# A change to a kernel

A Trainium2 kernel in Tile. Each change is traced through the code before it is run; then its result is given, and at the end why.

## The inputs

From the reference program:

~~~python
D_MODEL = 1024
BATCH = 1
SEQ = 512
DEPTH = 1
PLE_DIM = 256
BRANCH_WIDTH = 512
N_BRANCH = 3
SSM_WIDTH = BRANCH_WIDTH
SSM_GROUP = 16
SSM_GROUPS = SSM_WIDTH // SSM_GROUP
SSM_STATE = 64
DT_MIN = 1e-3
DT_MAX = 1e-1
CONV_WIDTH = BRANCH_WIDTH
CONV_TAPS = 3
HEAD_DIM = 64
N_Q_HEADS = BRANCH_WIDTH // HEAD_DIM
N_KV_HEADS = 2
GQA_GROUP = N_Q_HEADS // N_KV_HEADS
ATTN_WIDTH = N_Q_HEADS * HEAD_DIM
KV_WIDTH = N_KV_HEADS * HEAD_DIM
WINDOW = 128
BLOCK = WINDOW
ATTN_SCALE = 1.0 / math.sqrt(HEAD_DIM)
REL_BUCKETS = 32
REL_MAX_DIST = 128
FFN_HIDDEN = -(-8 * D_MODEL // (3 * 256)) * 256
RMS_EPS = 1e-6
IN_SIZES = (SSM_WIDTH, CONV_WIDTH, CONV_WIDTH, CONV_WIDTH, ATTN_WIDTH, KV_WIDTH, KV_WIDTH, N_BRANCH * D_MODEL)
IN_WIDTH = SSM_WIDTH + 3 * CONV_WIDTH + ATTN_WIDTH + 2 * KV_WIDTH + N_BRANCH * D_MODEL
kernel_name = "hybrid_s5_shortconv_swa_gated_trunk"
~~~

## The kernel

This version passes the check below. Parts that the changes do not touch are left out, as marked.

~~~python
import math
from collections import deque
from contextlib import ExitStack
import concourse.bass as bass
import concourse.tile as tile
from concourse import mybir
from concourse._compat import with_exitstack
F32 = mybir.dt.float32
F32R = mybir.dt.float32r
I32 = mybir.dt.int32
AF = mybir.ActivationFunctionType
ALU = mybir.AluOpType
PSUM = bass.MemoryType.PSUM
DRAM = bass.MemoryType.DRAM
T = 512
D = 1024
KD = D // 128
FFN = 2816
# ... lines 19 to 24 stand in the diff
NORM_AT = (1, 3, 4, 9, 10)
MAGIC = 12582912.0
TWO_PI_DN = 6.28318500518798828125
INV_2PI = 1.0 / (2.0 * math.pi)
PI_C1 = 6.28125
PI_C2 = 0.0019350051879882812
PI_C3 = 2.0 * math.pi - PI_C1 - PI_C2
# ... lines 32 to 43 stand in the diff
    c[:, C_ID:C_ID + 128] = np.eye(128, dtype=np.float32)
    dist = np.arange(384) - 127
    ok = (dist >= 0) & (dist < 128)
    dc = np.clip(dist, 0, 127)
    df = np.maximum(dc, 1).astype(np.float32)
    large = 16 + (np.log(df / np.float32(16)) / np.float32(math.log(8.0)) * np.float32(16)).astype(np.int32)
    bucket = np.where(dc < 16, dc, np.minimum(large, 31))
    for e in range(384):
        if ok[e]:
# ... lines 53 to 62 stand in the diff
    c[:, C_HP] = np.float32(math.pi / 2)
    return c
@with_exitstack
def hybrid_trunk_kernel(
    ctx: ExitStack,
    tc: tile.TileContext,
    x, p, rel_bias, norm_mix, w_in, lam_re, lam_im, b_re, b_im, c_re, c_im, ssm_d, log_dt,
    w_glu, conv_w, sinks, w_branch, w_out, norm_ffn, w_ffn_in, w_ffn_out, norm_ple,
    w_ple_gate, w_ple_proj, norm_final, cst_in, out,
):
    nc = tc.nc
    pe, act, dve, pool, sp = nc.tensor, nc.scalar, nc.vector, nc.gpsimd, nc.sync
    x2 = x[0]
    out2 = out[0]
    ctx.enter_context(tc.manual_schedule())
    def open_pool(stack, name, bufs=1, **kw):
        return stack.enter_context(tc.tile_pool(name=name, bufs=bufs, **kw))
    const = open_pool(ctx, "const")
# ... lines 81 to 85 left out
    dram = open_pool(ctx, "dram", space=DRAM)
# ... lines 87 to 90 left out
    def ps_t():
        return pst.tile([128, 512], F32, tag="t", name="t")
    cst = const.tile([128, C_N], F32, tag="cst", name="cst")
    ident = cst[:, C_ID:C_ID + 128]
    nhalf = const.tile([128, 1], F32, tag="nhalf", name="nhalf")
    pool.memset(nhalf, -0.5)
    def ccol(i, n=1):
        return cst[:, i:i + n]
    halves = []
    slabs = []
    def add_slab(ap, k, n, axis):
        s = len(slabs)
        slabs.append(dict(ap=ap, k=k, n=n, raw=None))
        cnt = 2 if k * n == 2048 else 1
        for i in range(cnt):
            halves.append(dict(s=s, i=i, cnt=cnt, axis=axis, hl=None))
# ... lines 107 to 112 left out
    def add_gate(r, pair):
        c0 = 2816 + r * 1024 + pair * 256
        add_slab(kn(W_IN[:, c0:c0 + 256]), 8, 256, "n")
# ... lines 116 to 136 left out
    for h0, hn in CHUNKS:
        for j in range(h0, h0 + hn, 2):
            for ab in range(2):
                c0 = ab * FFN + j * 128
                add_slab(kn(w_ffn_in[0][:, c0:c0 + 256]), 8, 256, "n")
# ... lines 142 to 150 left out
    state = dict(pump=0, delay=False, split=0, load=0, next=0, top=3, slot=0, pools=[hla] * 4)
    def emit_load():
# ... lines 153 to 156 left out
        sp.dma_start(out=v, in_=s["ap"])
        s["raw"] = v
    def emit_split():
# ... lines 160 to 177 left out
        act.copy(out=hi, in_=src)
        todo = [lambda: dve.tensor_tensor(lo, src, hi.bitcast(F32), ALU.subtract)]
        h["hl"], h["low"] = (hi, lo), lambda: todo and todo.pop()()
        later(LAG, h["low"])
# ... lines 182 to 207 left out
    def split_ap(src, hi, lo):
        act.copy(out=hi, in_=src)
        later(2, lambda: dve.tensor_tensor(lo, src, hi.bitcast(F32), ALU.subtract))
    def mm3(ps, wh, wl, ah, al, first, last):
        pe.matmul(ps, wh, ah, start=first, stop=False)
        pe.matmul(ps, wh, al, start=False, stop=False)
        pe.matmul(ps, wl, ah, start=False, stop=last)
    peq = deque()
    fine = []
    def later(d, fn):
        if state["delay"]:
            due.setdefault(state["pump"] + d, []).append(fn)
        else:
            fn()
# ... lines 222 to 226 left out
    def pump(tick=True):
# ... lines 228 to 234 left out
        if peq:
            peq.popleft()()
        if len(peq) > 6:
            peq.popleft()()
    def flush():
        while peq:
            peq.popleft()()
    def gemm_T(ps, hl, m0, ah, al, kn_, t0=0, t1=T):
        hi, lo = hl
        for k in range(kn_):
            mm3(ps[:, t0:t1], hi[:, k, m0:m0 + 128], lo[:, k, m0:m0 + 128],
# ... lines 246 to 255 left out
    def drain():
        while bg or peq:
# ... lines 258 to 261 left out
    def rstd_of(xt, junk):
# ... lines 263 to 265 left out
        dve.tensor_scalar(ms, ss, 1.0 / D, EPS, ALU.mult, ALU.add)
# ... lines 267 to 269 left out
    def norm_a(np_, xt):
        xn = np_.tile([128, D], F32, tag="xn", name="xn")
        return xn, rstd_of(xt, xn)
    def norm_b(a, xt, gain):
        xn, rs = a
        dve.scalar_tensor_tensor(xn, xt, rs, gain, ALU.mult, ALU.mult)
        return xn
    def norm_post(xn, dh, dl, t, bs=(0, 1)):
        for b in bs:
            pt = ps_t()
            for k in range(4):
                pe.transpose(pt[:, k * 128:(k + 1) * 128], xn[:, (4 * b + k) * 128:(4 * b + k + 1) * 128], ident)
            v = pt.rearrange("p (k t) -> p k t", k=4)
            split_ap(v, dh[:, 4 * b:4 * b + 4, t * 128:(t + 1) * 128], dl[:, 4 * b:4 * b + 4, t * 128:(t + 1) * 128])
    def load_gain(v, pool_):
        g = pool_.tile([128, D], F32, tag="g", name="g")
        sp.dma_start(out=g, in_=v.partition_broadcast(128))
        return g
    def h_tiles():
        a = hpool.tile([128, KD, T], F32R, tag="h", name="h")
        b = hpool.tile([128, KD, T], F32R, tag="l", name="l")
        return a, b
# ... lines 292 to 302 stand in the diff
        xc = tp.tile(shp, F32, tag="e_xc", name="e_xc")
        tt = tp.tile(shp, F32, tag="e_tt", name="e_tt")
        nn = tp.tile(shp, F32, tag="e_n", name="e_n")
        r = tp.tile(shp, F32, tag="e_r", name="e_r")
        q = tp.tile(shp, F32, tag="e_q", name="e_q")
        sh = tp.tile(shp, I32, tag="e_sh", name="e_sh")
        m = MAGIC + 127.0
        dve.tensor_scalar(xc, xin, -87.0, 88.0, ALU.max, ALU.min)
        dve.tensor_scalar(tt, xc, 1.4426950408889634, m, ALU.mult, ALU.add)
        yield 1
        dve.tensor_scalar(nn, tt, -m, None, ALU.add)
        dve.tensor_scalar(sh, tt.bitcast(I32), 23, None, ALU.logical_shift_left)
        dve.scalar_tensor_tensor(r, nn, -0.693359375, xc, ALU.mult, ALU.add)
        yield 1
        dve.scalar_tensor_tensor(r, nn, 2.12194440e-4, r, ALU.mult, ALU.add)
        dve.tensor_scalar(q, r, 1.0 / 5040.0, 1.0 / 720.0, ALU.mult, ALU.add)
        yield 1
        dve.tensor_tensor(q, q, r, ALU.mult)
        for c in (1.0 / 120.0, 1.0 / 24.0, 1.0 / 6.0, 0.5, 1.0):
            dve.scalar_tensor_tensor(q, q, c, r, ALU.add, ALU.mult)
            if c != 0.5:
                yield 1
        dve.scalar_tensor_tensor(o, q, 1.0, sh.bitcast(F32), ALU.add, ALU.mult)
        yield 1
    def turns(t, n):
        dve.tensor_scalar(n, t, MAGIC, -MAGIC, ALU.add, ALU.add)
        yield 1
        dve.tensor_tensor(t, t, n, ALU.subtract)
        yield 1
        dve.scalar_tensor_tensor(n, t, -1.0, t, ALU.mult, ALU.max)
        yield 1
    def prep_gen(tp):
        vr = tp.tile([16, 128], F32, tag="vr", name="vr")
        sp.dma_start(out=vr[0:4], in_=ssm_d[0].rearrange("(a b) -> a b", b=128))
        sp.dma_start(out=vr[4:16], in_=conv_w[0].rearrange("k (a b) -> (k a) b", b=128))
        rb = tp.tile([64, 8], F32, tag="rb", name="rb")
        dve.memset(rb[32:64], 1.0)
        sp.dma_start(out=rb[0:32], in_=rel_bias)
        sp.dma_start(out=sink_b, in_=sinks[0].partition_broadcast(128))
        lam = tp.tile([32, 2, 2, 64], F32, tag="lam", name="lam")
        for i, l in enumerate((lam_re, lam_im)):
            for j in range(2):
                sp.dma_start(out=lam[:, i, j, :], in_=l[0])
        ldt = tp.tile([128, 32], F32, tag="ldt", name="ldt")
        sp.dma_start(out=ldt, in_=log_dt[0].partition_broadcast(128))
        bt = tp.tile([32, 2, 1024], F32, tag="bt", name="bt")
        sp.dma_start(out=bt[:, 0, :], in_=b_re[0].rearrange("g n p -> g (n p)"))
        sp.dma_start(out=bt[:, 1, :], in_=b_im[0].rearrange("g n p -> g (n p)"))
        ctt = tp.tile([128, 4, 2, 64], F32, tag="ctt", name="ctt")
        sp.dma_start(out=ctt[:, :, 0, :], in_=c_re[0].rearrange("(a g) p n -> (g p) a n", a=4))
        sp.dma_start(out=ctt[:, :, 1, :], in_=c_im[0].rearrange("(a g) p n -> (g p) a n", a=4))
        yield
        ps = ps_t()
        pe.transpose(ps[:, 0:16], vr, ident[0:16, 0:16])
        dve.tensor_copy(vecs, ps[:, 0:16])
        yield 1
        ps = ps_t()
        pe.matmul(ps[0:8, 0:384], rb[0:33], cst[0:33, C_OH:C_OH + 384], start=True, stop=True)
        bo = tp.tile([8, 384], F32, tag="bo", name="bo")
        dve.tensor_copy(bo, ps[0:8, 0:384])
        sp.dma_start(out=bi_d, in_=bo)
        yield 1
        ps = ps_t()
        for i in range(2):
            pe.transpose(ps[:, i * 32:(i + 1) * 32], lam[:, i].rearrange("g j n -> g (j n)"), ident[0:32, 0:32])
        lt = tp.tile([128, 2, 32], F32, tag="lt", name="lt")
        dve.tensor_copy(lt, ps[:, 0:64].rearrange("p (i g) -> p i g", i=2))
        yield 1
        ps = ps_t()
        bv = bt.rearrange("g i (n q) -> g i n q", q=16)
        for q in range(16):
            pe.transpose(ps[:, q * 32:(q + 1) * 32], bv[:, :, :, q].rearrange("g i n -> g (i n)"), ident[0:32, 0:32])
        S3 = [128, 32, 16]
        T1 = tp.tile(S3, F32, tag="T1", name="T1")
        T2 = tp.tile(S3, F32, tag="T2", name="T2")
        psv = ps.rearrange("p (q g) -> p g q", q=16)
        act.copy(out=T1, in_=psv)
        act.copy(out=T2[0:64], in_=psv[64:128])
        act.copy(out=T2[64:128], in_=psv[0:64])
        yield 1
        tabs = tp.tile([128, 4, 512], F32, tag="tabs", name="tabs")
        ps = ps_t()
        for a in range(4):
            pe.transpose(ps[:, a * 128:(a + 1) * 128], ctt[:, a].rearrange("p i n -> p (i n)"), ident)
        act.copy(out=tabs[0:64, 2], in_=ps[0:64])
# ... lines 388 to 391 left out
        yield from prep_fine(tp, lt, ldt, T1, T2, tabs)
    def prep_fine(tp, lt, ldt, T1, T2, tabs):
        LR, LI = lt[:, 0], lt[:, 1]
        S3 = [128, 32, 16]
        S = [128, 32]
        def small(n):
            return tp.tile(S, F32, tag=n, name=n)
        dt, lr, mag, ang = small("dt"), small("lr"), small("mag"), small("ang")
        yield from exp_small(tp, dt, ldt, S)
        dve.tensor_tensor(lr, LR, dt, ALU.mult)
        dve.tensor_tensor(ang, LI, dt, ALU.mult)
        yield 1
        yield from exp_small(tp, mag, lr, S)
        n1, f1 = small("n1"), small("f1")
        dve.tensor_scalar(n1, ang, INV_2PI, MAGIC, ALU.mult, ALU.add)
        dve.tensor_scalar(n1, n1, -MAGIC, None, ALU.add)
        yield 1
        dve.scalar_tensor_tensor(f1, n1, -PI_C1, ang, ALU.mult, ALU.add)
        dve.scalar_tensor_tensor(f1, n1, -PI_C2, f1, ALU.mult, ALU.add)
        yield 1
        dve.scalar_tensor_tensor(f1, n1, -PI_C3, f1, ALU.mult, ALU.add)
        dve.tensor_scalar(f1, f1, INV_2PI, 0.5, ALU.mult, ALU.min)
# ... lines 414 to 464 stand in the diff
        dve.tensor_tensor(den, den, t1, ALU.add)
        dve.reciprocal(den, den)
        yield 1
        dve.tensor_scalar(nr, a_re, -1.0, None, ALU.add)
        dve.tensor_tensor(cr, nr, LR, ALU.mult)
        yield 1
        dve.tensor_tensor(t1, a_im, LI, ALU.mult)
        dve.tensor_tensor(cr, cr, t1, ALU.add)
        yield 1
        dve.tensor_tensor(cr, cr, den, ALU.mult)
        dve.tensor_tensor(ci, a_im, LR, ALU.mult)
        yield 1
        dve.tensor_tensor(t1, nr, LI, ALU.mult)
        dve.tensor_tensor(ci, ci, t1, ALU.subtract)
        yield 1
        dve.tensor_tensor(ci, ci, den, ALU.mult)
        scr, sci = small("scr"), small("sci")
        dve.tensor_scalar(scr, cr, ccol(C_SG), None, ALU.mult)
        yield 1
        dve.tensor_scalar(sci, ci, ccol(C_SG), None, ALU.mult)
        yield 1
        m1 = tp.tile(S3, F32, tag="uP", name="m1", bufs=2)
        def bc(a):
            return a.unsqueeze(2).to_broadcast(S3)
        bb = tabs[:, 0].rearrange("p (g q) -> p g q", q=16)
        bs = tabs[:, 1].rearrange("p (g q) -> p g q", q=16)
        dve.tensor_tensor(bb, T1, bc(cr), ALU.mult)
        dve.tensor_tensor(m1, T2, bc(sci), ALU.mult)
        yield 1
        dve.tensor_tensor(bb, bb, m1, ALU.add)
        m2 = tp.tile(S3, F32, tag="uP", name="m1", bufs=2)
        dve.tensor_tensor(bs, T2, bc(scr), ALU.mult)
        yield 1
        dve.tensor_tensor(m2, T1, bc(ci), ALU.mult)
        dve.tensor_tensor(bs, bs, m2, ALU.subtract)
# ... lines 500 to 506 stand in the diff
    stp = open_pool(st, "st")
    pr = ExitStack()
    prp = open_pool(pr, "prep", side="right")
    prep = prep_gen(prp)
    pin = stp.tile([128, 4, 256], F32, tag="pin", name="pin")
    wpp = stp.tile([128, 2, D], F32, tag="wpp", name="wpp")
    xts = [stp.tile([128, D], F32, tag=f"x{t}", name="xt") for t in range(4)]
    def load_p(t):
        sp.dma_start(out=pin[:, t:t + 2], in_=p[0, 0][t * 128:(t + 2) * 128].rearrange("(t p) n -> p t n", p=128))
    def load_wpp(n):
        c = slice(n * 512, n * 512 + 512)
        sp.dma_start(out=wpp[:, :, c], in_=kn(w_ple_proj[0])[:, :, c])
    def load_x(t):
        sp.dma_start(out=xts[t], in_=x2[t * 128:(t + 1) * 128, :])
    sp.dma_start(out=wpp[:, 0, 0:512], in_=kn(w_ple_proj[0])[:, 0, 0:512])
    sp.dma_start(out=ident, in_=cst_in[:, C_ID:C_ID + 128])
    load_p(0)
    sp.dma_start(out=wpp[:, 1, 0:512], in_=kn(w_ple_proj[0])[:, 1, 0:512])
# ... lines 525 to 533 left out
    sp.dma_start(out=cst[:, 128:C_N], in_=cst_in[:, 128:C_N])
# ... lines 535 to 543 left out
    wph = stp.tile([128, 2, D], F32R, tag="wph", name="wph")
    wpl = stp.tile([128, 2, D], F32R, tag="wpl", name="wpl")
    junk = stp.tile([128, D], F32, tag="junk", name="junk")
    def p_t(t):
        pt = ps_t()
        ptv = pt.rearrange("p (k t) -> p k t", k=2)
        for k in range(2):
            for i in range(2):
                pe.transpose(ptv[:, k, i * 128:(i + 1) * 128], pin[:, t + i, k * 128:(k + 1) * 128], ident)
        split_ap(ptv, pTh[:, :, t * 128:t * 128 + 256], pTl[:, :, t * 128:t * 128 + 256])
    def split_wpp(n, k):
        c = slice(n * 512, n * 512 + 512)
        act.copy(out=wph[:, k, c], in_=wpp[:, k, c])
        (dve, pool)[n].tensor_tensor(wpl[:, k, c], wpp[:, k, c], wph[:, k, c].bitcast(F32), ALU.subtract)
    stores = []
    def pp_tile(t, n):
        ts, c = slice(t * 128, (t + 1) * 128), slice(n * 512, n * 512 + 512)
        ps = ps_z()
# ... lines 562 to 564 left out
        po = stp.tile([128, 512], F32, tag="po", name="po", bufs=8)
        stores.append(lambda: sp.dma_start(out=pp_d[ts, c], in_=po))
        outs.append((po, ps))
    outs = []
    def pp_out(on_dve=False):
        po, ps = outs.pop(0)
        if on_dve:
            dve.tensor_copy(po, ps)
        else:
            act.copy(out=po, in_=ps)
# ... lines 575 to 603 left out
    pp_out()
    pp_tile(2, 1)
    post0(1)
    na(2)
    pp_out()
    pp_tile(3, 1)
    nb(2)
    pp_out()
    ahead()
    na(3)
    pp_out()
    nb(3)
    for f in stores:
        f()
    def z_tile():
        hl = take()
        ps = ps_z()
# ... lines 621 to 628 stand in the diff
    pu = [ps_z() for _ in range(3)]
    ahead()
    for d, t, b in POST0_AT:
        later(d, lambda t=t, b=b: post0(t, (b,)))
    for n in range(3):
        gemm_T(pu[n], hu[n], 0, hTh, hTl, KD, 0, 256)
    fine.append((prep, PREP_RATE))
    st.close()
    ph1 = ExitStack()
    yp = open_pool(ph1, "yhl", 2, reuse_waits="tile")
    def y_tiles():
        a = yp.tile([128, 4, T], F32R, tag="yh", name="yh")
        b = yp.tile([128, 4, T], F32R, tag="yl", name="yl")
        return a, b
    for n in range(3):
        gemm_T(pu[n], hu[n], 0, hTh, hTl, KD, 256, 512)
        retire(hu0 + n)
# ... lines 646 to 649 left out
    at = ExitStack()
# ... lines 651 to 653 left out
    ps = z_tile()
    for v in range(2):
        src = ps[64 * v:64 * v + 64]
        for o in (0, 64):
            act.copy(out=KH[v][o:o + 64], in_=src)
        for o in (0, 64):
            dve.tensor_tensor(KL[v][o:o + 64], src, KH[v][o:o + 64].bitcast(F32), ALU.subtract)
    step()
    ps = z_tile()
    vT = ap_.tile([128, T], F32, tag="vT", name="vT")
    act.copy(out=vT, in_=ps)
    bias = ap_.tile([128, 8, 256], F32, tag="bias", name="bias")
    bsrc = bi_d[:, :]
    sp.dma_start(out=bias, in_=bass.AP(tensor=bsrc.tensor, offset=bsrc.offset, ap=[[1, 128], [384, 8], [1, 256]]))
# ... lines 668 to 671 left out
    for c in range(4):
        ps = z_tile()
        if c == 0:
            def v_tr():
                pt = ps_t()
                for b in range(4):
                    pe.transpose(pt[:, b * 128:(b + 1) * 128], vT[:, b * 128:(b + 1) * 128], ident)
                split_ap(pt.rearrange("p (b n) -> p b n", b=4), vh, vl)
            later(4, v_tr)
        for o in range(2):
# ... lines 682 to 685 left out
            Q.append(q)
        for o in range(2):
            q = Q[2 * c + o]
            hi = q[64 * o:64 * o + 64].bitcast(F32)
            dve.scalar_tensor_tensor(q[64 - 64 * o:128 - 64 * o], ps[64 * o:64 * o + 64], 0.125, hi,
                                     ALU.mult, ALU.subtract)
# ... lines 692 to 700 left out
    def qk_parts(u):
        kv, blk = u.kv, u.blk
        ks, kw, k0 = u.ks, u.kw, blk * 128 - (128 - u.ks)
        u.s = sfp.tile([128, 4, 256], F32, tag="s", name="s_t", bufs=4)
        u.mx = sm.tile([128, 4], F32, tag="mx", name="mx")
        def pair(pr_):
            pq = ps_t()
            for hh in range(2):
                q = Q[4 * kv + 2 * pr_ + hh][:, blk * 128:(blk + 1) * 128]
                o = pq[:, hh * 256:hh * 256 + kw]
                pe.matmul(o, q, KH[kv][:, k0:k0 + kw], start=True, stop=False)
                pe.matmul(o, q, KL[kv][:, k0:k0 + kw], start=False, stop=True)
            for hh in range(2):
                h = 2 * pr_ + hh
                brev = bias[:, 4 * kv + h, ::-1]
                dve.tensor_tensor_reduce(u.s[:, h, ks:256], pq[:, hh * 256:hh * 256 + kw], brev[:, ks:256],
                                         1.0, sink_b[:, 4 * kv + h:4 * kv + h + 1],
                                         ALU.add, ALU.max, u.mx[:, h:h + 1])
# ... lines 719 to 724 left out
            dve.tensor_tensor(sx, nm, sink_b[:, 4 * kv:4 * kv + 4], ALU.add)
            u.dn, u.sx = dn, sx
            def exps():
                for h in range(4):
                    act.activation(out=u.s[:, h, ks:256], in_=u.s[:, h, ks:256], func=AF.Exp,
                                   bias=nm[:, h:h + 1], accum_out=dn[:, h:h + 1])
                act.activation(out=sx, in_=sx, func=AF.Exp)
            later(2, exps)
        return [lambda: pair(0), lambda: pair(1)]
    def nrm_parts(u):
        def go():
            dve.tensor_tensor(u.dn, u.dn, u.sx, ALU.add)
# ... lines 737 to 740 left out
    def tr_parts(u):
        u.PT = []
        def one(half):
            pt = ps_t()
            for h in range(4):
                pe.transpose(pt[:, h * 128:(h + 1) * 128], u.s[:, h, half * 128:(half + 1) * 128], ident)
            Ph = sfp.tile([128, 512], F32R, tag=f"Ph{half}", name="Ph")
            Pl = sfp.tile([128, 512], F32R, tag=f"Pl{half}", name="Pl")
            split_ap(pt, Ph, Pl)
            u.PT.append((u.blk - 1 + half, Ph, Pl))
        return [lambda h=h: one(h) for h in range(u.ks // 128, 2)]
    def pv_parts(u):
        def go():
            kv, blk = u.kv, u.blk
            po = ps_z()
            for i, (kb, Ph, Pl) in enumerate(u.PT):
                wv = vh[:, kb, 64 * kv:64 * kv + 64]
                wl = vl[:, kb, 64 * kv:64 * kv + 64]
                mm3(po[0:64], wv, wl, Ph, Pl, i == 0, i == len(u.PT) - 1)
            pv = po[0:64].rearrange("p (a b t) -> p b a t", a=2, b=2)
            at_ = [(slice(64 * o, 64 * o + 64), slice(2 * kv, 2 * kv + 2), slice(blk * 128, (blk + 1) * 128))
                   for o in range(2)]
            for o in range(2):
                act.copy(out=yah[at_[o]], in_=pv[:, o])
            def lows():
                for o in range(2):
                    dve.tensor_tensor(yal[at_[o]], pv[:, o], yah[at_[o]].bitcast(F32), ALU.subtract)
            later(2, lows)
        return [go]
    units = []
    for blk in range(4):
        for kv in range(2):
            u = Unit()
            u.kv, u.blk, u.ks = kv, blk, (0 if blk else 128)
            u.kw = 256 - u.ks
            units.append(u)
    PER, OFF = 10, (0, 2, 9, 15, 17, 23)
    def attn_fine():
        due = {}
        for i, u in enumerate(units):
            parts = qk_parts(u) + nrm_parts(u) + tr_parts(u) + pv_parts(u)
            offs = OFF if u.ks == 0 else OFF[:3] + OFF[4:]
            for o, f in zip(offs, parts):
                due.setdefault(i * PER + o, []).append(f)
# ... lines 785 to 788 left out
    fine.append((attn_fine(), 1))
    for pair in range(2):
        cc, acc = [], []
        for i in range(2):
            ps = z_tile()
            c = cvp.tile([128, T], F32, tag="cc", name="cc", bufs=2)
            act.copy(out=c, in_=ps)
            cc.append(c)
            step()
        for i in range(2):
# ... lines 799 to 803 left out
            a = cvp.tile([128, T], F32, tag="acc", name="acc", bufs=2)
# ... lines 805 to 807 left out
            w_ = [tap(k).to_broadcast([128, T]) for k in range(3)]
            pool.tensor_tensor(a, v[:, 0:T], w_[0], ALU.mult)
            pool.tensor_tensor(a1, v[:, 1:T + 1], w_[1], ALU.mult)
            pool.tensor_tensor(a, a, a1, ALU.add)
            pool.tensor_tensor(a1, v[:, 2:T + 2], w_[2], ALU.mult)
            pool.tensor_tensor(a, a, a1, ALU.add)
            acc.append(a)
            step()
        for i in range(2):
            ch = 2 * pair + i
            ps = z_tile()
            dve.tensor_tensor(acc[i], ps, acc[i], ALU.mult)
            split_ap(acc[i], ych[:, ch], ycl[:, ch])
            step()
    drain()
    at.close()
    mg_st = ExitStack()
    mp = open_pool(mg_st, "merge")
    merged = mp.tile([128, KD, T], F32, tag="merged", name="merged")
# ... lines 827 to 852 stand in the diff
        dve.tensor_tensor(E, t4(0), p4(pre, 1), ALU.mult)
# ... lines 854 to 948 stand in the diff
        pool.tensor_tensor(qq, yc, yc, ALU.mult)
        dve.tensor_scalar(qq, qq, 0.044715, 1.0, ALU.mult, ALU.add)
# ... lines 951 to 957 stand in the diff
        yield
    slot_n = [0]
    SSM_SLOTS = {0: 0, 5: 1, 10: 2, 15: 3}
    def slot():
        if slot_n[0] in SSM_SLOTS:
            bg.append(ssm_gen(SSM_SLOTS[slot_n[0]]))
        slot_n[0] += 1
        step()
    def gates():
        r = []
        for i in range(2):
            ps = z_tile()
            sg = sgp[0].tile([128, T], F32, tag="sg", name="sg", bufs=sgp[1])
            act.activation(out=sg, in_=ps, func=AF.Sigmoid)
            r.append(sg)
            slot()
        return r
    def branch(d0, sgs, yh, yl, mode, mh=None, ml=None):
        hl = take()
        for i in range(2):
# ... lines 978 to 980 left out
            if mode == 0:
                act.copy(out=merged[:, d], in_=ps)
                continue
            dve.tensor_tensor(sgs[i], ps, sgs[i], ALU.mult)
            dve.tensor_tensor(merged[:, d], merged[:, d], sgs[i], ALU.add)
# ... lines 986 to 1002 left out
    for m in range(4):
        ps = ps_z()
# ... lines 1005 to 1007 left out
        sg = sp_.tile([128, T], F32, tag="sa", name="gs")
        act.activation(out=sg, in_=ps, func=AF.Sigmoid)
        yv = sp_.tile([128, T], F32, tag="sc", name="yv")
        dve.tensor_tensor(yv, ysh[:, m].bitcast(F32), ysl[:, m].bitcast(F32), ALU.add)
# ... lines 1012 to 1030 left out
    xr = xp.tile([128, 4, D], F32, tag="xr", name="xr")
    sp.dma_start(out=xr, in_=x2.rearrange("(t p) d -> p t d", p=128))
    wk = open_pool(ctx, "work", 2)
    gain = load_gain(norm_ffn[0], gainp)
    def accum(t, n, ps):
        dst = xr[:, t, n * 512:(n + 1) * 512]
        dve.tensor_tensor(dst, ps, dst, ALU.add)
    def td_mm(ps, ah, al, kk, ts, hi, lo, k, last, ns=slice(0, 512)):
# ... lines 1039 to 1041 left out
    def td_outer_k(ah, al, kn_, n):
        pss = [ps_z() for _ in range(4)]
        for h in range(kn_ // 2):
            hi, lo = take()
            for t in range(4):
                for k in range(2):
                    kk = 2 * h + k
                    td_mm(pss[t], ah, al, kk, slice(t * 128, (t + 1) * 128), hi, lo, k, kk == kn_ - 1)
# ... lines 1050 to 1052 left out
    def td_gemm(ah, al, kn_, pre_fn=None):
# ... lines 1054 to 1057 left out
        nh = kn_ // 2
        h0 = group(nh)
        for t in range(4):
            ahead()
            ps = ps_z()
            for kk in range(kn_):
                hi, lo = halves[h0 + kk // 2]["hl"]
                td_mm(ps, ah, al, kk, slice(t * 128, (t + 1) * 128), hi, lo, kk % 2, kk == kn_ - 1)
# ... lines 1066 to 1070 left out
    class Norm:
        def __init__(self, gain):
            self.gain, self.h = gain, None
        def pre(self, t):
            xt = xr[:, t]
            xn = wk.tile([128, D], F32, tag="xn", name="xn")
# ... lines 1077 to 1081 left out
            def rstd():
                dve.tensor_scalar(ms, ss, 1.0 / D, EPS, ALU.mult, ALU.add)
# ... lines 1084 to 1088 left out
            for d, fn in zip(NORM_AT, (square, rstd, lambda: dve.scalar_tensor_tensor(
                    xn, xt, rs, self.gain, ALU.mult, ALU.mult), lambda: post(0), lambda: post(1))):
                later(d, fn)
    nf = Norm(gain)
    td_gemm(mh, ml, 8, nf.pre)
    mst.close()
    ppp = open_pool(ctx, "pp")
    ppt = ppp.tile([128, 4, D], F32, tag="ppt", name="ppt")
# ... lines 1097 to 1099 left out
    for ci, (h0, hn) in enumerate(CHUNKS):
        gh = fp.tile([128, 8, T], F32R, tag="gh", name="gh")
        gl = fp.tile([128, 8, T], F32R, tag="gl", name="gl")
        for j in range(0, hn, 2):
            sil = []
            first = ci == 0 and j == 0
            if first:
                hTh, hTl = nf.h
                (hf0, hls), pf = take_n(4), []
                for i in range(4):
                    ahead()
                    ps = ps_z()
                    pf.append(ps)
                    gemm_T(ps, hls[i], 0, hTh, hTl, KD, 0, 256)
            for i in range(2):
# ... lines 1115 to 1120 left out
                s = fp.tile([128, T], F32, tag="sil", name="sil", bufs=3)
                act.activation(out=s, in_=ps, func=AF.Silu)
                sil.append(s)
# ... lines 1124 to 1132 left out
        if ci == 1:
            gain = load_gain(norm_final, gainp)
            sp.dma_start(out=ppt, in_=pp_d.rearrange("(t p) d -> p t d", p=128))
        if ci == 2:
            td_gemm(gh, gl, hn, npl.pre)
# ... lines 1138 to 1141 left out
    xg = ep.tile([128, 4, D], F32, tag="xg", name="xg")
    ssq = ep.tile([128, 4, 4], F32, tag="ssq", name="ssq")
    ah, al = npl.h
    def finish(t, ps, c0, w, si, last):
        cs = slice(c0, c0 + w)
        sg = ep.tile([128, 512], F32, tag="pg", name="pg", bufs=3)
        act.activation(out=sg[:, 0:w], in_=ps, func=AF.Sigmoid)
        part = ssq[:, t, si:si + 1]
        def add():
            dve.tensor_tensor(sg[:, 0:w], sg[:, 0:w], ppt[:, t, cs], ALU.mult)
            dve.tensor_tensor(xr[:, t, cs], xr[:, t, cs], sg[:, 0:w], ALU.add)
            dve.tensor_tensor(xg[:, t, cs], xr[:, t, cs], gain[:, cs], ALU.mult)
        def square():
            act.activation(out=sg[:, 0:w], in_=xr[:, t, cs], func=AF.Square, accum_out=part)
        def total():
            if si == 0:
                dve.tensor_scalar(part, part, 1.0 / D, EPS, ALU.mult, ALU.add)
            else:
                dve.scalar_tensor_tensor(part, part, 1.0 / D, ssq[:, t, si - 1:si], ALU.mult, ALU.add)
# ... lines 1161 to 1164 left out
            later(1, lambda: scale(rs))
        def scale(rs):
            for hf in range(2):
                cs = slice(hf * 512, hf * 512 + 512)
                if hf:
                    act.activation(out=xg[:, t, cs], in_=xg[:, t, cs], func=AF.Copy, scale=rs)
                else:
                    dve.tensor_scalar(xg[:, t, cs], xg[:, t, cs], rs, None, ALU.mult)
                sp.dma_start(out=out2[t * 128:(t + 1) * 128, cs], in_=xg[:, t, cs])
        later(1, add)
        later(3, square)
        later(5, total)
    for n in range(2):
        h0 = group(4)
        for t in range(4):
            ahead()
            ts = slice(t * 128, (t + 1) * 128)
            pieces = [(0, 512)] if n == 0 or t < 3 else [(0, 384), (384, 128)]
            for pi, (c0, w) in enumerate(pieces):
                ps = ps_z()
                for kk in range(8):
                    hi, lo = halves[h0 + kk // 2]["hl"]
                    td_mm(ps[:, 0:w], ah, al, kk, ts, hi, lo, kk % 2, kk == 7, slice(c0, c0 + w))
# ... lines 1188 to 1190 left out
                finish(t, ps[:, 0:w], n * 512 + c0, w, n + pi, n == 1 and pi == len(pieces) - 1)
# ... lines 1192 to 1196 left out
_OUTS = [((1, 512, 1024), 'float32')]
def kernel(**inputs):
# ... lines 1199 to 1201 left out
    from concourse import mybir as _mybir
    from concourse.bass_utils import run_bass_kernel_spmd as _run
# ... lines 1204 to 1206 left out
    for name, a in named:
        a = _np.ascontiguousarray(a)
        arrays[f"in_{name}_dram"] = a
        args.append(nc.dram_tensor(f"in_{name}_dram", a.shape, _mybir.dt.from_np(a.dtype), kind="ExternalInput").ap())
    for i, (shape, dtype) in enumerate(_OUTS):
        dt = _mybir.dt.from_np(_np.dtype(dtype))
        args.append(nc.dram_tensor(f"out_{i}_dram", shape, dt, kind="ExternalOutput").ap())
# ... lines 1214 to 1218 left out
~~~

## The check

Each version is built for the chip and then run in the instruction-level simulator with its race detector on. The run must end, and the outputs must be finite and agree with the reference within bounds. A version can fail by a data race, a semaphore race, a deadlock, NaN or inf, wrong values, a read of memory that it has not written, or a refusal by the build. The simulator fills memory that was never written with NaN and refuses most reads of bytes that still belong to an earlier tile. Tile gives a tile its slot at its first write; tiles of one tag take their slots in the order in which the code first writes them, while other ready work may be reordered; a deadlock over slots is found when the kernel is built. The race detector takes semaphore waits and drains, with what follows from them, as order. Queue order serves between TensorE's matmuls and transposes, except in the row-tile case below; on another engine it does not order a compute instruction's write after an earlier compute instruction's read, whatever the distance. It also counts as data races, when nothing orders them, two engines on one PSUM bank and 32-partition quadrant, reads included; two matmuls from different row tiles of one tiling mode into one bank and quadrant; and two Pool instructions in which different Q7 cores both read or both write the same 16 partitions, the cores being counted from each operand's start partition. A wait on an engine's compute instruction covers its earlier compute instructions. Most reads of SBUF or PSUM bytes last written under another tensor's name are refused, padding included.

## Change 1, to the kernel above

~~~diff
--- before.py
+++ after.py
@@ -19,6 +19,7 @@
 EPS = 1e-6
 NEG = -1.0e30
 LAG = 3
+TBW = 512 + 2 * 1024
 WARM = 2
 PREP_RATE = 2
 POST0_AT = ((3, 2, 0), (5, 2, 1), (8, 3, 0), (10, 3, 1))
@@ -32,12 +33,12 @@
 C_ID = 0
 C_OH = 128
 C_CI = 512
-C_CM = 576
-C_KI = 640
-C_SG = 649
-C_SP = 650
-C_HP = 651
-C_N = 652
+C_CM = 640
+C_KI = 768
+C_SG = 773
+C_SP = 774
+C_HP = 775
+C_N = 776
 def _const_table():
     import numpy as np
     c = np.zeros((128, C_N), np.float32)
@@ -53,10 +54,10 @@
             c[bucket[e], C_OH + e] = 1.0
         else:
             c[32, C_OH + e] = NEG
-    c[:, C_CI:C_CI + 64] = np.arange(64, dtype=np.float32)
-    c[:, C_CM:C_CM + 64] = 1.0
+    c[:, C_CI:C_CI + 128] = np.arange(128, dtype=np.float32)
+    c[:, C_CM:C_CM + 128] = 1.0
     c[:, C_CM] = 0.0
-    c[:, C_KI:C_KI + 9] = 8.0 - np.arange(9, dtype=np.float32)
+    c[:, C_KI:C_KI + 5] = 4.0 - np.arange(5, dtype=np.float32)
     c[:64, C_SG] = -1.0
     c[64:, C_SG] = 1.0
     c[:, C_SP] = c[:, C_SG] * np.float32(TWO_PI_DN)
@@ -292,11 +293,11 @@
     pp_d = dram.tile([T, D], F32, tag="pp", name="pp")
     su_d = dram.tile([512, 512], F32, tag="su", name="su")
     sy_d = dram.tile([512, 512], F32, tag="sy", name="sy")
-    tb_d = dram.tile([128, 4 * 1536], F32, tag="tb", name="tb")
+    tb_d = dram.tile([128, 4 * TBW], F32, tag="tb", name="tb")
     bi_d = dram.tile([8, 384], F32, tag="bi", name="bi")
-    pre = const.tile([128, 32, 9], F32, tag="pre", name="pre")
-    pim = const.tile([128, 32, 9], F32, tag="pim", name="pim")
-    mag8 = const.tile([128, 32], F32, tag="mag8", name="mag8")
+    pre = const.tile([128, 32, 5], F32, tag="pre", name="pre")
+    pim = const.tile([128, 32, 5], F32, tag="pim", name="pim")
+    mag4 = const.tile([128, 32], F32, tag="mag4", name="mag4")
     sink_b = const.tile([128, 8], F32, tag="sinkb", name="sink_b")
     vecs = const.tile([128, 16], F32, tag="vecs", name="vecs")
     def exp_small(tp, o, xin, shp):
@@ -414,51 +415,51 @@
         yield 1
         dve.tensor_scalar(f1, f1, -0.5, None, ALU.max)
         yield 1
-        S9 = [128, 32, 9]
-        tk = tp.tile(S9, F32, tag="tk", name="tk")
-        nk = tp.tile(S9, F32, tag="nk", name="nk")
-        mg = tp.tile(S9, F32, tag="mg", name="mg")
-        dve.tensor_tensor(tk, f1.unsqueeze(2).to_broadcast(S9),
-                          ccol(C_KI, 9).unsqueeze(1).to_broadcast(S9), ALU.mult)
+        S5 = [128, 32, 5]
+        tk = tp.tile(S5, F32, tag="tk", name="tk")
+        nk = tp.tile(S5, F32, tag="nk", name="nk")
+        mg = tp.tile(S5, F32, tag="mg", name="mg")
+        dve.tensor_tensor(tk, f1.unsqueeze(2).to_broadcast(S5),
+                          ccol(C_KI, 5).unsqueeze(1).to_broadcast(S5), ALU.mult)
         yield from turns(tk, nk)
         act.activation(out=pim, in_=tk, func=AF.Sin, scale=TWO_PI_DN)
         act.activation(out=pre, in_=nk, func=AF.Sin, scale=-TWO_PI_DN, bias=ccol(C_HP))
-        dve.memset(mg[:, :, 8:9], 1.0)
-        dve.tensor_copy(mg[:, :, 7:8], mag.unsqueeze(2))
-        yield 1
-        dve.tensor_tensor(mg[:, :, 6:7], mg[:, :, 7:8], mg[:, :, 7:8], ALU.mult)
-        dve.tensor_tensor(mg[:, :, 4:6], mg[:, :, 6:8], mg[:, :, 6:7].to_broadcast([128, 32, 2]), ALU.mult)
-        yield 1
-        dve.tensor_tensor(mg[:, :, 0:4], mg[:, :, 4:8], mg[:, :, 4:5].to_broadcast([128, 32, 4]), ALU.mult)
-        dve.tensor_copy(mag8.unsqueeze(2), mg[:, :, 0:1])
+        dve.memset(mg[:, :, 4:5], 1.0)
+        dve.tensor_copy(mg[:, :, 3:4], mag.unsqueeze(2))
+        yield 1
+        dve.tensor_tensor(mg[:, :, 2:3], mg[:, :, 3:4], mg[:, :, 3:4], ALU.mult)
+        dve.tensor_tensor(mg[:, :, 0:2], mg[:, :, 2:4], mg[:, :, 2:3].to_broadcast([128, 32, 2]), ALU.mult)
+        yield 1
+        dve.tensor_copy(mag4.unsqueeze(2), mg[:, :, 0:1])
         yield 1
         dve.tensor_tensor(pim, pim, mg, ALU.mult)
         dve.tensor_tensor(pre, pre, mg, ALU.mult)
         yield 1
-        f8, n8 = small("f8"), small("n8")
-        dve.tensor_scalar(f8, f1, 8.0, None, ALU.mult)
-        dve.tensor_scalar(n8, f8, MAGIC, -MAGIC, ALU.add, ALU.add)
-        yield 1
-        dve.tensor_tensor(f8, f8, n8, ALU.subtract)
-        yield 1
-        SC = [128, 8, 64]
-        th = tp.tile([128, 4, 8, 64], F32, tag="bt", name="th")
-        nh = tp.tile([128, 4, 8, 64], F32, tag="nh", name="nh")
+        f4, n4 = small("f4"), small("n4")
+        dve.tensor_scalar(f4, f1, 4.0, None, ALU.mult)
+        dve.tensor_scalar(n4, f4, MAGIC, -MAGIC, ALU.add, ALU.add)
+        yield 1
+        dve.tensor_tensor(f4, f4, n4, ALU.subtract)
+        yield 1
+        SC = [128, 8, 128]
+        th = tp.tile([128, 2, 8, 128], F32, tag="bt", name="th")
+        nh = tp.tile([128, 2, 8, 128], F32, tag="nh", name="nh")
         for ct in range(4):
-            dve.tensor_tensor(th[:, ct], f8[:, ct * 8:ct * 8 + 8].unsqueeze(2).to_broadcast(SC),
-                              ccol(C_CI, 64).unsqueeze(1).to_broadcast(SC), ALU.mult)
+            tv, nv = th[:, ct % 2], nh[:, ct % 2]
+            dve.tensor_tensor(tv, f4[:, ct * 8:ct * 8 + 8].unsqueeze(2).to_broadcast(SC),
+                              ccol(C_CI, 128).unsqueeze(1).to_broadcast(SC), ALU.mult)
             yield 1
-            yield from turns(th[:, ct], nh[:, ct])
+            yield from turns(tv, nv)
             yield 1
-            for tg, off, kw in ((th, 1024, dict(scale=ccol(C_SP))), (nh, 512, dict(scale=-TWO_PI_DN, bias=ccol(C_HP)))):
-                v = tg[:, ct].rearrange("p g c -> p (g c)")
+            for tg, off, kw in ((tv, 1536, dict(scale=ccol(C_SP))), (nv, 512, dict(scale=-TWO_PI_DN, bias=ccol(C_HP)))):
+                v = tg.rearrange("p g c -> p (g c)")
                 def sin(v=v, off=off, kw=kw, ct=ct):
                     act.activation(out=v, in_=v, func=AF.Sin, **kw)
-                    sp.dma_start(out=tb_d[:, ct * 1536 + off:ct * 1536 + off + 512], in_=v)
+                    sp.dma_start(out=tb_d[:, ct * TBW + off:ct * TBW + off + 1024], in_=v)
                 later(3, sin)
                 yield 1
         den, nr, cr, ci, t1 = small("den"), small("nr"), small("cr"), small("ci"), small("t1")
-        a_re, a_im = pre[:, :, 7], pim[:, :, 7]
+        a_re, a_im = pre[:, :, 3], pim[:, :, 3]
         dve.tensor_tensor(den, LR, LR, ALU.mult)
         dve.tensor_tensor(t1, LI, LI, ALU.mult)
         yield 1
@@ -500,7 +501,7 @@
         yield 1
         yield 1
         for ct in range(4):
-            sp.dma_start(out=tb_d[:, ct * 1536:ct * 1536 + 512].rearrange("p (a n) -> p a n", a=4),
+            sp.dma_start(out=tb_d[:, ct * TBW:ct * TBW + 512].rearrange("p (a n) -> p a n", a=4),
                          in_=tabs[:, :, ct * 128:(ct + 1) * 128])
         yield 1
     st = ExitStack()
@@ -621,8 +622,8 @@
         gemm_T(ps, hl, 0, hTh, hTl, KD)
         return ps
     def u_out(n, ps):
-        uP = prp.tile([128, 8, 64], F32, tag="uP", name="uP", bufs=2)
-        act.copy(out=uP, in_=ps.rearrange("p (c j) -> p j c", j=8))
+        uP = prp.tile([128, 4, 128], F32, tag="uP", name="uP", bufs=2)
+        act.copy(out=uP, in_=ps.rearrange("p (c j) -> p j c", j=4))
         sp.dma_start(out=su_d[n * 128:(n + 1) * 128, :], in_=uP.rearrange("p j c -> p (j c)"))
     state["delay"] = True
     hu0, hu = take_n(3)
@@ -827,26 +828,29 @@
     sst = ExitStack()
     sgp = [open_pool(sst, "sg"), 2]
     sp_ = open_pool(sst, "ssm", 2)
-    dbuf = sp_.tile([128, 8, 8, 16], F32, tag="D", name="dbuf", bufs=1)
+    dbuf = sp_.tile([128, 4, 4, 16], F32, tag="D", name="dbuf", bufs=1)
+    Dg = sp_.tile([128, 4, 128], F32, tag="Dg", name="Dg", bufs=1)
     pool.memset(dbuf, 0.0)
+    pool.memset(Dg, 0.0)
     ybox = []
-    SE = [128, 8, 8, 16]
-    SC = [128, 8, 64]
+    SE = [128, 8, 4, 16]
+    SC = [128, 4, 128]
     def ssm_gen(ct):
         rows = slice(ct * 128, (ct + 1) * 128)
-        g0 = ct * 8
+        g0, c0 = ct * 8, ct * TBW
         tb = sp_.tile([128, 512], F32, tag="tb", name="tb")
-        sp.dma_start(out=tb, in_=tb_d[:, ct * 1536:ct * 1536 + 512])
+        sp.dma_start(out=tb, in_=tb_d[:, c0:c0 + 512])
         uu = sp_.tile(SC, F32, tag="uu", name="uu")
-        for j in range(8):
-            sp.dma_start(out=uu[16 * j:16 * j + 16],
-                         in_=su_d[rows, j * 64:(j + 1) * 64].rearrange("(g q) c -> q g c", q=16))
+        for b in range(2):
+            for j in range(4):
+                sp.dma_start(out=uu[64 * b + 16 * j:64 * b + 16 * j + 16], in_=su_d[rows, j * 128:(j + 1) * 128]
+                             .rearrange("(a b q) c -> b q a c", b=2, q=16)[b])
         def t3(i):
             return tb[:, i * 128:(i + 1) * 128].rearrange("p (g q) -> p g q", q=16)
         def t4(i):
             return t3(i).unsqueeze(2).to_broadcast(SE)
         def p4(tab, m0):
-            return tab[:, g0:g0 + 8, m0:m0 + 8].unsqueeze(3).to_broadcast(SE)
+            return tab[:, g0:g0 + 8, m0:m0 + 4].unsqueeze(3).to_broadcast(SE)
         yield
         E = sp_.tile(SE, F32, tag="EW", name="E", bufs=3)
         tmp = sp_.tile(SE, F32, tag="ewt", name="ewt", bufs=1)
@@ -854,95 +858,117 @@
         pool.tensor_tensor(tmp, t4(1), p4(pim, 1), ALU.mult)
         dve.tensor_tensor(E, E, tmp, ALU.add)
         yield
-        kps = ps_t()
-        ET = sp_.tile([128, 8, 128], F32, tag="ET", name="ET", bufs=1)
-        def k_one(g):
-            pe.matmul(kps[:, g * 16:(g + 1) * 16], E[:, g].rearrange("p m q -> p (m q)"), t3(2)[:, g],
-                      start=True, stop=True)
-            if g == 7:
-                ko = sp_.tile([128, 128], F32, tag="ko", name="ko")
-                act.copy(out=ko, in_=kps[:, 0:128])
-                for i in range(8):
-                    sp.dma_start(out=dbuf[0:128 - 16 * i, i].rearrange("p g q -> p (g q)"), in_=ko[16 * i:128])
-        def e_tr(b):
+        ET = sp_.tile(SC, F32, tag="ET", name="ET", bufs=1)
+        kps = []
+        def e_pair(a):
+            return E[:, 2 * a:2 * a + 2].rearrange("p g m q -> p (g m q)")
+        def e_tr():
             pt = ps_t()
-            for g in range(4):
-                pe.transpose(pt[:, g * 128:(g + 1) * 128], E[:, 4 * b + g].rearrange("p m q -> p (m q)"), ident)
-            act.copy(out=ET[:, 4 * b:4 * b + 4].rearrange("p g n -> p (g n)"), in_=pt)
-        for b in range(2):
-            peq.append(lambda b=b: e_tr(b))
-        for g in range(0, 8, 2):
-            peq.append(lambda g=g: (k_one(g), k_one(g + 1)))
+            for a in range(4):
+                pe.transpose(pt[:, a * 128:(a + 1) * 128], e_pair(a), ident)
+            act.copy(out=ET.rearrange("p a n -> p (a n)"), in_=pt)
+        def k_two(a0):
+            if a0 == 0:
+                kps.append(ps_t())
+            kv = kps[0][:, 0:128].rearrange("p (a n) -> p a n", a=4)
+            for a in (a0, a0 + 1):
+                pe.matmul(kv[:, a], e_pair(a), tb[:, 256 + a * 32:288 + a * 32], start=True, stop=True)
+            if a0 == 0:
+                return
+            ko = sp_.tile([128, 4, 16], F32, tag="ko", name="ko")
+            for b in range(2):
+                r = slice(64 * b, 64 * b + 64)
+                act.copy(out=ko[r], in_=kv[r, :, 16 * b:16 * b + 16])
+            act.copy(out=dbuf[:, 0], in_=ko)
+            for b in range(2):
+                for i in range(1, 4):
+                    sp.dma_start(out=dbuf[64 * b:64 * b + 64 - 16 * i, i], in_=ko[64 * b + 16 * i:64 * b + 64])
+        peq.append(e_tr)
+        for a in (0, 2):
+            peq.append(lambda a=a: k_two(a))
         W = sp_.tile(SE, F32, tag="EW", name="W", bufs=3)
         tmp = sp_.tile(SE, F32, tag="ewt", name="ewt", bufs=1)
         dve.tensor_tensor(W, t4(2), p4(pre, 0), ALU.mult)
         pool.tensor_tensor(tmp, t4(3), p4(pim, 0), ALU.mult)
         dve.tensor_tensor(W, W, tmp, ALU.add)
-        mt = sp_.tile(SC, F32, tag="mt", name="mt", bufs=1)
-        dve.tensor_tensor(mt, mag8[:, g0:g0 + 8].unsqueeze(2).to_broadcast(SC),
-                          ccol(C_CM, 64).unsqueeze(1).to_broadcast(SC), ALU.mult)
-        cs = sp_.tile([128, 2, 512], F32, tag="cs", name="cs", bufs=1)
-        sp.dma_start(out=cs, in_=tb_d[:, ct * 1536 + 512:(ct + 1) * 1536].rearrange("p (a n) -> p a n", a=2))
-        cosT = cs[:, 0].rearrange("p (g c) -> p g c", g=8)
-        sinT = cs[:, 1].rearrange("p (g c) -> p g c", g=8)
+        cs = sp_.tile([128, 2, 8, 128], F32, tag="cs", name="cs", bufs=1)
+        sp.dma_start(out=cs.rearrange("p a g c -> p a (g c)"),
+                     in_=tb_d[:, c0 + 512:c0 + TBW].rearrange("p (a n) -> p a n", a=2))
         yield
-        vps = ps_t()
-        v3 = vps.rearrange("p (g c) -> p g c", g=8)
-        box = {}
-        def v_one(g):
-            pe.matmul(vps[:, g * 64:(g + 1) * 64], ET[:, g], uu[:, g], start=True, stop=True)
-            if g < 7:
+        vps, svs = {}, {}
+        def v_two(a):
+            h = a // 2
+            if a % 2 == 0:
+                vps[h] = ps_t()
+            v3 = vps[h].rearrange("p (g c) -> p g c", g=4)
+            for b in range(2):
+                r = slice(64 * b, 64 * b + 64)
+                pe.matmul(v3[:, 2 * (a % 2) + b], ET[r, a], uu[r, a], start=True, stop=True)
+            if a % 2 == 0:
                 return
+            cosT, sinT = cs[:, 0, 4 * h:4 * h + 4], cs[:, 1, 4 * h:4 * h + 4]
+            mt = sp_.tile(SC, F32, tag="mt", name="mt")
+            dve.tensor_tensor(mt, mag4[:, g0 + 4 * h:g0 + 4 * h + 4].unsqueeze(2).to_broadcast(SC),
+                              ccol(C_CM, 128).unsqueeze(1).to_broadcast(SC), ALU.mult)
             vsw = sp_.tile(SC, F32, tag="sa", name="vsw")
             act.copy(out=vsw[0:64], in_=v3[64:128])
             act.copy(out=vsw[64:128], in_=v3[0:64])
-            G = sp_.tile(SC, F32, tag="sb", name="G")
+            G = sp_.tile(SC, F32, tag="sb", name="G", bufs=3)
             dve.tensor_tensor(G, v3, cosT, ALU.mult)
             pool.tensor_tensor(vsw, vsw, sinT, ALU.mult)
-            dve.tensor_tensor(G, G, vsw, ALU.subtract)
-            R = sp_.tile(SC, F32, tag="sa", name="R")
-            dve.tensor_tensor_scan(R.rearrange("p g c -> p (g c)"), mt.rearrange("p g c -> p (g c)"),
-                                   G.rearrange("p g c -> p (g c)"), 0.0, ALU.mult, ALU.add)
-            gsw = sp_.tile(SC, F32, tag="sc", name="gsw")
-            act.copy(out=gsw[0:64], in_=R[64:128])
-            act.copy(out=gsw[64:128], in_=R[0:64])
-            sv = sp_.tile(SC, F32, tag="sb", name="sv")
-            dve.memset(sv[:, :, 0:1], 0.0)
-            dve.tensor_tensor(sv[:, :, 1:64], R[:, :, 0:63], cosT[:, :, 0:63], ALU.mult)
-            pool.tensor_tensor(gsw, gsw, sinT, ALU.mult)
-            dve.tensor_tensor(sv[:, :, 1:64], sv[:, :, 1:64], gsw[:, :, 0:63], ALU.add)
-            box["sv"] = sv
-        for g in range(0, 8, 2):
-            peq.append(lambda g=g: (v_one(g), v_one(g + 1)))
-        yield
-        Dg = sp_.tile(SE, F32, tag="EW", name="Dg", bufs=3)
-        act.copy(out=Dg, in_=dbuf.rearrange("p i g q -> p g i q"))
+            def rot_in():
+                dve.tensor_tensor(G, G, vsw, ALU.subtract)
+                R = sp_.tile(SC, F32, tag="sa", name="R")
+                dve.tensor_tensor_scan(R.rearrange("p g c -> p (g c)"), mt.rearrange("p g c -> p (g c)"),
+                                       G.rearrange("p g c -> p (g c)"), 0.0, ALU.mult, ALU.add)
+                gsw = sp_.tile(SC, F32, tag="sc", name="gsw")
+                act.copy(out=gsw[0:64], in_=R[64:128])
+                act.copy(out=gsw[64:128], in_=R[0:64])
+                sv = sp_.tile(SC, F32, tag="sb", name="sv", bufs=3)
+                dve.memset(sv[:, :, 0:1], 0.0)
+                dve.tensor_tensor(sv[:, :, 1:128], R[:, :, 0:127], cosT[:, :, 0:127], ALU.mult)
+                pool.tensor_tensor(gsw, gsw, sinT, ALU.mult)
+                svs[h] = sv
+                later(4, lambda: dve.tensor_tensor(sv[:, :, 1:128], sv[:, :, 1:128], gsw[:, :, 0:127], ALU.add))
+            later(3, rot_in)
+        for a in range(4):
+            peq.append(lambda a=a: v_two(a))
         yield
         yield
+        for b in range(2):
+            r = slice(64 * b, 64 * b + 64)
+            act.copy(out=Dg[r, :, r].rearrange("p a (i q) -> p a i q", q=16),
+                     in_=dbuf[r].rearrange("p i a q -> p a i q"))
+        yield
         yps = ps_t()
-        def y_one(g):
-            o = yps[:, g * 64:(g + 1) * 64]
-            pe.matmul(o, W[:, g].rearrange("p i q -> p (i q)"), box["sv"][:, g], start=True, stop=False)
-            pe.matmul(o, Dg[:, g].rearrange("p i q -> p (i q)"), uu[:, g], start=False, stop=True)
-            if g < 7:
+        def y_one(a):
+            o = yps[:, a * 128:(a + 1) * 128]
+            pe.matmul(o, Dg[:, a], uu[:, a], start=True, stop=False)
+            for b in range(2):
+                g = 2 * a + b
+                pe.matmul(o[64 * b:64 * b + 64], W[:, g].rearrange("p i q -> p (i q)"), svs[g // 4][:, g % 4],
+                          start=False, stop=True)
+            if a < 3:
                 return
             ys = sp_.tile(SC, F32, tag="ya", name="ys", bufs=1)
-            act.copy(out=ys, in_=yps.rearrange("p (g c) -> p g c", g=8))
-            for i in range(8):
-                sp.dma_start(out=sy_d[rows, i * 64:(i + 1) * 64].rearrange("(g q) c -> q g c", q=16),
-                             in_=ys[16 * i:16 * i + 16])
+            act.copy(out=ys.rearrange("p a c -> p (a c)"), in_=yps)
+            for b in range(2):
+                for i in range(4):
+                    sp.dma_start(out=sy_d[rows, i * 128:(i + 1) * 128]
+                                 .rearrange("(a b q) c -> b q a c", b=2, q=16)[b],
+                                 in_=ys[64 * b + 16 * i:64 * b + 16 * i + 16])
             un = sp_.tile(SC, F32, tag="un", name="un", bufs=1)
-            sp.dma_start(out=un, in_=su_d[rows, :].rearrange("p (j c) -> p j c", j=8))
+            sp.dma_start(out=un, in_=su_d[rows, :].rearrange("p (j c) -> p j c", j=4))
             yr = sp_.tile(SC, F32, tag="yb", name="yr", bufs=1)
-            sp.dma_start(out=yr, in_=sy_d[rows, :].rearrange("p (i c) -> p i c", i=8))
-            box["un"], box["yr"] = un, yr
-        for g in range(8):
-            peq.append(lambda g=g: y_one(g))
+            sp.dma_start(out=yr, in_=sy_d[rows, :].rearrange("p (i c) -> p i c", i=4))
+            svs["un"], svs["yr"] = un, yr
+        for a in range(4):
+            peq.append(lambda a=a: y_one(a))
         yield
         yield
         yield
         yield
-        un, yr = box["un"], box["yr"]
+        un, yr = svs["un"], svs["yr"]
         yc = sp_.tile(SC, F32, tag="ya", name="yc", bufs=1)
         dve.scalar_tensor_tensor(yc, un[:, ::-1, :], vecs[:, ct:ct + 1], yr, ALU.mult, ALU.add)
         qq = sp_.tile(SC, F32, tag="un", name="qq", bufs=1)
@@ -951,7 +977,7 @@
         dve.tensor_tensor(qq, qq, yc, ALU.mult)
         act.activation(out=qq, in_=qq, func=AF.Sigmoid, scale=1.5957691216057308)
         yu = sp_.tile([128, T], F32, tag="yb", name="yu", bufs=1)
-        dve.tensor_tensor(yu.rearrange("p (c i) -> p i c", i=8)[:, ::-1, :], yc, qq, ALU.mult)
+        dve.tensor_tensor(yu.rearrange("p (c i) -> p i c", i=4)[:, ::-1, :], yc, qq, ALU.mult)
         if not ybox:
             ybox.append(y_tiles())
         split_ap(yu, ybox[0][0][:, ct], ybox[0][1][:, ct])
~~~

### Trace

1. The hunks in order.
- `TBW = 2560`; constants move, `C_CI` and `C_CM` widen to 128, `C_KI` shrinks to 5, `C_N = 776`.
- `tb_d` is [128, 10240]; `pre`, `pim` are [128,32,5]; `mag8` becomes `mag4`.
- `prep_fine`: powers 4..0; `th`, `nh` are [128,2,8,128], indexed `ct % 2`, with deferred `sin` and store.
- Store of `tabs` at `ct * TBW`.
- `u_out`: `uP` is [128,4,128].
- `ssm_gen`: new `dbuf`, persistent `Dg`, `uu` loaded in two partition halves, new `e_tr`, `k_two`, `v_two`, `rot_in`, `y_one`; PSUM tag "t"; SBUF tags sa, sb, sc, mt, cs, EW.
- `yu` is rearranged with `i=4`.

2. Constants. `C_CI` covers 512..639, `C_CM` 640..767, `C_KI` 768..772, and the three single columns are 773, 774, 775. All lie below 776, and `cst[:, 128:C_N]` loads them. `mg[4]=1`, `mg[3]=m`, `mg[2]=m²`, `mg[0:2] = mg[2:4]*m² = (m⁴, m³)`. This matches `4.0 - arange(5)`. `pre[:, :, 3]` is power 1, as index 7 was before.

3. `tb_d` layout for ct=0: tabs in 0..511, cos in 512..1535, sin in 1536..2559. For ct=3 the base is 7680 and the end is 10240, the tile's width. The `cs` load reads `c0+512 : c0+2560` as two runs of 1024, cos first, which agrees with `cosT = cs[:, 0, ...]`.

4. Does the reuse of `th[:, ct % 2]` overtake the deferred `sin`? Trip ct issues `later(3, sin)` for `tv`, yields, then for `nv`, yields. Trip ct+1 works in the other half and holds 1+3+1+2 = 7 yields. At `PREP_RATE = 2` that is about 3.5 pumps.
- `tv`: 9 yields lie between its `later` and the write `dve.tensor_tensor(tv, ...)` of trip ct+2, or 4.5 pumps, more than 3.
- `nv`: its first rewrite is in `turns`, after 1+7+1 = 9 yields, again beyond 3 pumps.
The lines of `pump` that run `due` and `fine` are left out, so the count assumes two yields per pump. On that count the sine and its store are traced before the overwrite. `th` is 2·8·128·4 = 8192 B, the size of tag "bt".

5. `uu`. For each b and j the DMA fills partitions 64b+16j..64b+16j+15, all a and c. b=0, j=0 gives 0..15, and b=1, j=3 gives 112..127, so the tile is fully written. The row of `su_d` is a·32+b·16+q, which is group g = 2a+b.

6. `e_tr`. `e_pair(a)` has 2·4·16 = 128 columns ordered (b, m, q). The transpose puts them on partitions 64b+16m+q, the layout of `uu`. Four transposes of 128 columns fill one bank, each reading all 128 partitions. `act.copy` writes all of `ET`.

7. `k_two`. `kv[:, a]` is [128,32]; lhsT is [128,128] and rhs `tb[:, 256+32a:288+32a]` holds the C table of groups 2a and 2a+1. Each matmul is a single start/stop group on its own columns, all with K=128 from partition 0. The copies take the diagonal blocks, `kv[0:64,:,0:16]` and `kv[64:128,:,16:32]`, both on ScalarE, so `ko` is complete. The shifts for i=1 write partitions 0..47 from 16..63, and for i=3 write 0..15 from 48..63. The rest of `dbuf` keeps the zeros of `pool.memset(dbuf, 0.0)`.

8. `v_two`, the operands. `vps[h] = ps_t()` is [128,512] fp32, 2048 B per partition, one bank. The loop is:
`r = slice(64 * b, 64 * b + 64)`
`pe.matmul(v3[:, 2 * (a % 2) + b], ET[r, a], uu[r, a], start=True, stop=True)`
- a=0, b=0: operands on partitions 0..63, K=64, output columns 0..127, partitions 0..127.
- a=0, b=1: operands on partitions 64..127, K=64, output columns 128..255, partitions 0..127.
- a=1: columns 256..383 from partitions 0..63, then 384..511 from 64..127, same tile.
- a=2 and a=3 repeat this in `vps[1]`.

9. Do the two matmuls of one call conflict? The Trainium skill, "TensorE: Matmul & The Clock Gate", states that the row of the tile position comes from the start partition of lhsT and rhs. So b=0 is row tile 0 and b=1 is row tile 64. Both have K=64 and M=128, hence one tiling mode. Both write all four quadrants of the same bank. The Trainium skill, "PSUM — Partial Sum Buffer", states that different row tiles may not access one bank at the same time, that software has to synchronise them, and that disjoint columns of a bank and quadrant still collide.

10. Is anything ordering them? The two matmuls are adjacent in the loop. The second reads `ET[64:128, a]` and `uu[64:128, a]`, produced by one ScalarE copy and by DMAs, none of which follows the first matmul. Its output columns are disjoint from the first's, so there is no data dependence. No manual dependence, drain or separate PSUM tile stands between them. Tile gives two TensorE instructions queue order only, and the check refuses queue order across row tiles of one tiling mode that write one bank and quadrant. The removed `v_one` used `ET[:, g]` and `uu[:, g]` with K=128, a single row tile, so the conflict is new. It arises at ct=0, a=0, on every schedule: a PSUM bank conflict.

11. Slots, since a build deadlock would come earlier. `v_two(1)` and `v_two(3)` are two pops apart.
- Tag "sa" (2 slots): `vsw0`, `vsw1`, then `R0` three pumps after `v_two(1)`. `R0` needs the slot of `vsw0`, last read by `dve.tensor_tensor(G, G, vsw, ALU.subtract)` on the line before. `R1` follows `vsw1` likewise.
- Tag "sb" (3 slots): `G0`, `G1`, `sv0`, then `sv1` takes the slot of `G0`, freed by the first scan.
- "mt" and "sc" have 2 slots for h=0 and h=1. "EW" now holds only `E` and `W`.
No cycle shows. The depth of `pst` is left out. The SBUF total cannot be formed; `cs` grows by 4096 B, "sb" and "mt" by 2048 B each, `Dg` adds 2048 B, while "EW" falls by 6144 B and `dbuf`, `ET`, "ewt" fall by 7168 B together.

12. `Dg` and `y_one`. The copies write the two diagonal 64×64 blocks, and the off-diagonal blocks keep the memset zeros. In `y_one(a)` the first matmul has `start=True` on 128 partitions and sets the bits of its 128 columns. The two following matmuls have K=128, M=64 and write partitions 0..63 and 64..127. These are column tiles on different quadrants, and they accumulate on set bits. `y_one(a+1)` clears bits only after group a has finished.

13. Deferred work against `y_one`. `svs[h]` is set 3 pumps after `v_two`, and the last add comes 4 pumps later. Three yields separate the queueing of `v_two` from that of `y_one`; the pumps per yield depend on `step`, which is left out. If `y_one` came after `rot_in` but before the last add, `sv` would miss a term, later in the run than step 10.

14. Weighing. Constants, layouts, accumulation flags and slot counts close on the printed lines. The timing in steps 4 and 13 rests on omitted lines and is only possible trouble. The pair of matmuls in `v_two`, from row tiles 0 and 64 into one bank with no wait between them, is certain on every schedule. The race detector should stop the run at the first `v_two` call of `ssm_gen(0)`.

Verdict before the run: it fails with a data race (chance of passing: 6 in 100).

### Result

The version failed with a data race.

~~~text
PsumBankConflict: PSUM bank conflict (core 0): PE WRITE(t_2054) and the earlier PE WRITE(t_2054) both use PSUM bank 5, partitions 0-31, and nothing orders them: the earlier instruction is PE instruction #964 and engine PE is only synchronized with PE instructions through #935. PSUM collision: two Tensor Engine matmuls from different row tiles (stationary operands at SBUF partitions 0 and 64, tiling mode 64x128) write the same PSUM bank quadrant (partitions 0-127 and 0-127) without ordering. The PE array runs different row tiles of one tiling mode concurrently; on trn2 this is NRT error 1004 (PSUM_COLLISION) at 4 or more fp32 columns per matmul and silently wrong sums at 1-2 columns.
Prior Instruction I-2055 :  PE Matmult wait:S[Activation_49]>=172 out=[dt.float32@t_2054_set:[[512, 128], [1, 128]]] in=[dt.float32@uu_1902_set:[[512, 64], [1, 128]], dt.float32@ET_1984_set:[[512, 64], [1, 128]]] start_tensor_calc=True stop_tensor_calc=True tile_size=(64, 128) tile_position=(0, 0) 
Current Instruction I-2056 :  PE Matmult wait:S[DMAHW0_49]>=160 out=[dt.float32@t_2054_set+128:[[512, 128], [1, 128]]] in=[dt.float32@uu_1902_set+32768:[[512, 64], [1, 128]], dt.float32@ET_1984_set+32768:[[512, 64], [1, 128]]] start_tensor_calc=True stop_tensor_calc=True tile_size=(64, 128) tile_position=(64, 0) 
~~~

## Trying a fix

Step 10 of the trace found this fault. I-2055 and I-2056 are the `b=0` and `b=1` matmuls at stationary partitions 0 and 64, both writing `t_2054` in bank 5. PE #964 is ordered only through #935. Each row tile needs its own PSUM tile; both readers must then gather the alternate groups.

~~~diff
--- before.py
+++ after.py
@@ -900,9 +900,9 @@
             h = a // 2
             if a % 2 == 0:
-                vps[h] = ps_t()
-            v3 = vps[h].rearrange("p (g c) -> p g c", g=4)
+                vps[h] = [ps_t(), ps_t()]
+            vo = (a % 2) * 128
             for b in range(2):
                 r = slice(64 * b, 64 * b + 64)
-                pe.matmul(v3[:, 2 * (a % 2) + b], ET[r, a], uu[r, a], start=True, stop=True)
+                pe.matmul(vps[h][b][:, vo:vo + 128], ET[r, a], uu[r, a], start=True, stop=True)
             if a % 2 == 0:
                 return
@@ -912,8 +912,13 @@
                               ccol(C_CM, 128).unsqueeze(1).to_broadcast(SC), ALU.mult)
             vsw = sp_.tile(SC, F32, tag="sa", name="vsw")
-            act.copy(out=vsw[0:64], in_=v3[64:128])
-            act.copy(out=vsw[64:128], in_=v3[0:64])
             G = sp_.tile(SC, F32, tag="sb", name="G", bufs=3)
-            dve.tensor_tensor(G, v3, cosT, ALU.mult)
+            vswp = vsw.rearrange("p (a b) c -> p b a c", b=2)
+            Gp = G.rearrange("p (a b) c -> p b a c", b=2)
+            cosp = cosT.rearrange("p (a b) c -> p b a c", b=2)
+            for b in range(2):
+                vb = vps[h][b][:, 0:256].rearrange("p (a c) -> p a c", a=2)
+                act.copy(out=vswp[0:64, b], in_=vb[64:128])
+                act.copy(out=vswp[64:128, b], in_=vb[0:64])
+                dve.tensor_tensor(Gp[:, b], vb, cosp[:, b], ALU.mult)
             pool.tensor_tensor(vsw, vsw, sinT, ALU.mult)
             def rot_in():
~~~

Within each half, row tile 0 writes only one bank and row tile 64 only another; a reused slot waits for its ScalarE and VectorE readers. `vsw` and `G` remain full and in group order, and the pump delays stay. Two "t" banks are now live together, and four are taken per generator; the depth of `pst` is left out but is likely at least two. The timing doubts of steps 4 and 13 remain and could show as wrong values. Chance of passing: 77 in 100.

The patched version passed the check.

The pass bears out the cause: with one PSUM tile per `b`, the pair no longer meets in one bank. The patch cures the fault and leaves the two matmuls free to overlap; it was not run on a chip. It gives up the compact layout: half of each `v_two` bank is idle, and six reader instructions replace three. "four are taken per generator" holds for `v_two` alone: `e_tr`, `k_two` and `y_one` make it seven. #964 is I-2055 itself, the earlier matmul; it is the order known at I-2056 that reaches only #935. "Each row tile needs its own PSUM tile" is stricter than the rule: a real wait between the two matmuls would also order them, at the price of their overlap.

## Why change 1 failed

The Trainium skill, "PSUM — Partial Sum Buffer", gives the rule: matmuls from different row tiles of one tiling mode must not write one bank and quadrant unsynchronised, even on disjoint columns. The passing kernel's `v_one` used all 128 partitions of `ET[:, g]`, one row tile, so queue order served.

A chip would likely be harmed (not run): that page reports error 1004 from 4 fp32 columns per matmul, and these write 128.

The trace in hindsight. Steps 8 to 10 decided it: operands on different row tiles, one bank, no wait.

The byte counts of step 11 stand. `dbuf` falls from 4096 to 1024, "ewt" from 4096 to 2048 and `ET` from 4096 to 2048, 7168 together; the "EW" figure, 3 × 2048 = 6144, holds too.

Steps 4 and 13 rested on left-out lines of `pump` and `step`, step 11 on the depth of `pst`. The failing version already ran, so the build had accepted its slots and space. The patched version asks for two "t" tiles at once and passes, so their depth serves that as well. It keeps the moments at which `rot_in` and the last add are queued, and its values agree with the reference: the gaps of steps 4 and 13 did no visible harm in this run.

To carry over. When a change makes matmuls of one tiling mode start at different row tiles, for example by taking operands with K=64 from partitions 0 and 64, check that no two of them write one bank and quadrant unless a wait or an explicit drain orders them. A PSUM tile for each row tile is one way to ensure that. Disjoint columns of one bank and TensorE queue order do not protect different row tiles.
